# A change to a kernel

A Trainium2 kernel in Tile. Each change is traced through the code before it is run; then its result is given, and at the end why.

## The inputs

From the reference program:

~~~python
D_MODEL = 1024
BATCH = 1
SEQ = 2048
DEPTH = 1
CHUNK = 64
N_META = 16
Q_BLOCK = 128
D_MIX = D_MODEL
D_POOL = D_MIX // 2
POOL_WINDOWS = (2, 4, 8, 16)
N_POOL_GROUPS = len(POOL_WINDOWS)
POOL_GROUP = D_POOL // N_POOL_GROUPS
N_HEADS = 4
QK_NOPE = 128
QK_ROPE = 64
V_HEAD = 128
D_ATTN = N_HEADS * V_HEAD
Q_LORA = 256
KV_LORA = 128
ROPE_THETA = 10000.0
EPS = 1e-6
SPLIT_POINTS = (D_POOL, 2 * D_POOL, 2 * D_POOL + Q_LORA,
                2 * D_POOL + Q_LORA + KV_LORA,
                2 * D_POOL + Q_LORA + KV_LORA + QK_ROPE)
D_IN = 2 * D_POOL + Q_LORA + KV_LORA + QK_ROPE + D_ATTN
kernel_name = "hymba_pool_mla_hybrid"
_drawn_inputs = setup_inputs
def setup_inputs(seed: int = 0) -> dict:
    key = jax.random.key(seed)
    ks = jax.random.split(key, 16)
    f32 = jnp.float32
    def nrm(k, shape, scale):
        return jax.random.normal(k, shape, f32) * scale
    return {
        "x": nrm(ks[0], (BATCH, SEQ, D_MODEL), 1.0),
        "meta_tokens": nrm(ks[1], (N_META, D_MODEL), 1.0),
        "norm_g": 1.0 + nrm(ks[2], (DEPTH, D_MODEL), 0.02),
        "w_in": nrm(ks[3], (DEPTH, D_MODEL, D_IN), D_MODEL ** -0.5),
        "q_norm_g": 1.0 + nrm(ks[4], (DEPTH, Q_LORA), 0.02),
        "w_q_b": nrm(ks[5], (DEPTH, Q_LORA, N_HEADS * (QK_NOPE + QK_ROPE)), Q_LORA ** -0.5),
        "kv_norm_g": 1.0 + nrm(ks[6], (DEPTH, KV_LORA), 0.02),
        "w_kv_b": nrm(ks[7], (DEPTH, KV_LORA, N_HEADS * (QK_NOPE + V_HEAD)), KV_LORA ** -0.5),
        "pool_w": nrm(ks[8], (DEPTH, N_POOL_GROUPS, POOL_GROUP, POOL_GROUP), POOL_GROUP ** -0.5),
        "pool_scale": 1.0 + nrm(ks[9], (DEPTH, D_POOL), 0.02),
        "w_out": nrm(ks[10], (DEPTH, D_MIX, D_MODEL), D_MIX ** -0.5),
        "final_norm_g": 1.0 + nrm(ks[11], (D_MODEL,), 0.02),
    }
def setup_inputs(seed=0):
    import zlib
    import numpy as np
    out = dict(_drawn_inputs(seed))
    spreads = {}
    factors = {'meta_tokens': 5.875,
     'norm_g': 5.569,
     'q_norm_g': 8.0,
     'kv_norm_g': 8.0,
     'pool_scale': 8.0,
     'final_norm_g': 2.827}
    for name, (base, spread) in spreads.items():
        noise = np.random.default_rng([zlib.crc32(name.encode()), seed]).standard_normal(out[name].shape)
        drawn = base * np.exp(spread * noise) if base else spread * noise
        out[name] = __import__('jax').numpy.asarray(drawn.astype(out[name].dtype))
    for name, factor in factors.items():
        out[name] = (out[name] * factor).astype(out[name].dtype)
    return out
~~~

## The kernel

This version passes the check below. Parts that the changes do not touch are left out, as marked.

~~~python
from contextlib import ExitStack
import numpy as np
import concourse.bass as bass
import concourse.tile as tile
from concourse import mybir
from concourse.masks import make_identity
F32 = mybir.dt.float32
F32R = mybir.dt.float32r
F16 = mybir.dt.float16
I32 = mybir.dt.int32
AF = mybir.ActivationFunctionType
ALU = mybir.AluOpType
AX = mybir.AxisListType
P = 128
D = 1024
SEQ = 2048
META = 16
L = SEQ + META
H = 4
CH = 64
KT = D // P
NJ = (L + P - 1) // P
G = 256
NG = SEQ // G
EPS = 1e-6
ALPHA = float(192.0 ** -0.5)
WINDOWS = (2, 4, 8, 16)
SV = float(2.0 ** 8)
UNSCALE = float(2.0 ** -9)
LNP = float(14.0 * np.log(2.0))
LPOOL = (0, 1, 1, 1, 1)
KLO = 1024
PGT = 4
A_ROWS = (0, 0, 0, 1, 1, 1, 1, 1, 1, 1, 1, 1, 1)
A_LAG = 0
B1_LAG = 1
B2_LAG = 0
ATT1 = (2, 4, 2)
ATT2 = (4, 4, 7)
# ... lines 40 to 52 stand in the diff
PTM = 1
XLP = 5
LASTP = ((0, 512), (512, 256), (768, 256))
N_WARM = 18
UB = 2
RB = 1
# ... lines 59 to 68 stand in the diff
    for i in range(n):
        nc.tensor.matmul(ps[:, i * P:(i + 1) * P], lhsT=cols[:, i:i + 1].broadcast_to([P, P]), rhs=ident, start=True, stop=True)
    nc.vector.reduce_max(out=out, in_=ps[:, :n * P].rearrange("p (n q) -> p n q", n=n), axis=AX.X)
def power_scale(nc, mx, inv, sc, up):
    nc.vector.tensor_scalar(out=inv, in0=mx, scalar1=float(2.0 ** -60), scalar2=None, op0=ALU.max)
    iv, sv = inv.bitcast(I32), sc.bitcast(I32)
    nc.vector.tensor_scalar(out=iv, in0=iv, scalar1=0x7F800000, scalar2=None, op0=ALU.bitwise_and)
    nc.vector.tensor_scalar(out=sv, in0=iv, scalar1=-1.0, scalar2=float((254 + up) << 23), op0=ALU.mult, op1=ALU.add)
def hymba(tc, hT, hcat, tab, w_tok, w_m, w_out, wqT, wqr, wkT, wv, pool_w,
          gains, gkv, gfin, out):
# ... lines 79 to 81 left out
    def open_pool(name, bufs=1, side=None, space=None):
        kw = dict(name=name, bufs=bufs)
        if not space:
            kw["reuse_waits"] = "tile"
        if side:
            kw["side"] = side
        if space:
            kw["space"] = space
        cm = tc.tile_pool(**kw)
        return cm, cm.__enter__()
    def close_pool(cm):
        cm.__exit__(None, None, None)
    ps_cm, psp = open_pool("psp", space=PSUM)
    def bank(tag, name):
        return psp.tile([P, 512], F32, name=name, tag=tag, bufs=NS if tag == "s" else 8 - NS)
    dr_cm, drp = open_pool("drp", space=bass.MemoryType.DRAM)
    const_cm, cp = open_pool("const", side="left")
    zero = cp.tile([P, 256], F16, name="zero")
    nc.vector.memset(zero, 0.0)
    pz = bank("m", "pz")
    for i in range(N_WARM):
        nc.tensor.matmul(pz[:, :256], lhsT=zero[:, :P], rhs=zero, start=True, stop=True)
    ident = cp.tile([P, P], F32, name="ident")
    make_identity(nc, ident)
    expo = cp.tile([P, 2], F32, name="expo")
    nc.gpsimd.memset(expo, -0.5)
    inv2 = cp.tile([P, 2], F32, name="inv2")
    nc.gpsimd.memset(inv2[:, 0:1], 1.0 / 256.0)
    nc.gpsimd.memset(inv2[:, 1:2], 1.0 / 128.0)
    gains_t = cp.tile([P, KT + 2 + 1 + H], F32, name="gains_t")
    nc.scalar.dma_start(out=gains_t, in_=gains)
    gin_t, gq_t, gkv_t, psc_t = gains_t[:, 0:8], gains_t[:, 8:10], gains_t[:, 10:11], gains_t[:, 11:15]
    warm = cp.tile([P, 1], F32, name="warm")
    nc.scalar.activation(out=warm, in_=expo[:, 0:1], func=AF.Exp)
    psh_t = cp.tile([P, H], F32, name="psh_t")
    nc.vector.tensor_scalar(out=psh_t, in0=psc_t, scalar1=0.5, scalar2=None, op0=ALU.mult)
    rall = cp.tile([P, 18], F32, name="rall")
    nc.gpsimd.memset(rall, 1.0)
    gxs = cp.tile([P, KT], F32, name="gxs")
    ginv = cp.tile([P, 1], F32, name="ginv")
    wsc = cp.tile([P, 12], F32, name="wsc")
# ... lines 123 to 128 stand in the diff
    kx_cm, kx = open_pool("kx", side="right")
    khi = kx.tile([P, 2, 2, L - KLO], F32R, name="khi", tag="khi", bufs=1, padded_shape=[P, 2, 2, 1088])
    vh = kv.tile([P, NJ, P], F16, name="vh")
    vl = kv.tile([P, NJ, P], F16, name="vl")
    vc = kv.tile([P, NJ - 1, P], F16, name="vc")
    nc.gpsimd.memset(vc, 0.0)
    weh = kv.tile([P, 2, H, P], F32R, name="weh")
    wel = kv.tile([P, 2, H, P], F32R, name="wel")
    wrh = kv.tile([P, 2, G], F32R, name="wrh")
    wrl = kv.tile([P, 2, G], F32R, name="wrl")
# ... lines 139 to 142 left out
    q_cm, qp = open_pool("qp", side="left")
    att1_cm, att1 = open_pool("att1", side="left")
    a_cm, ap = open_pool("ph0", side="right")
    xb = {}
    def load_tile(j):
        c0 = j * P
        T = min(P, L - c0)
        raw = ap.tile([P, KT, P], F32, name=f"raw{j}", tag="raw", bufs=2)
        xb[j] = (T, raw)
        nc.sync.dma_start(out=raw[:, :, :T], in_=hT[:, :, c0:c0 + T])
    def load_rest(j):
        c0 = j * P
        T, raw = xb[j]
        xt = ap.tile([P, D], F32, name=f"xt{j}", tag="xt", bufs=2)
        nc.sync.dma_start(out=xt[:T], in_=hcat[c0:c0 + T, :])
        tb = ap.tile([P, 2, 64], F32, name=f"tb{j}", tag="tb", bufs=TBB)
        nc.sync.dma_start(out=tb[:T], in_=tab[c0:c0 + T].rearrange("t (a b) -> t a b", a=2))
        xb[j] = (T, raw, xt, tb)
    wth = ap.tile([P, KT, 448], F32R, name="wth")
    wtl = ap.tile([P, KT, 448], F32R, name="wtl")
    p0 = {}
    for j in range(4):
        p0[j] = (None, None, bank("s", f"tok{j}"))
        xb[j] = (P, None)
    for c in range(4):
        wpool, wtag, wbufs = ((ap, "xt", 2), (qp, "oh", 1), (ap, "xt", 2), (qp, "ol", 1))[c]
        wraw = wpool.tile([P, 2, 448], F32, name=f"wraw{c}", tag=wtag, bufs=wbufs, padded_shape=[P, 2, 512])
        xraw, xh0, xl0 = ((ap if c < 2 else qp).tile([P, 2, 512], d, name=f"{n}0_{c}", tag=t if c < 2 else t2, bufs=2)
                          for n, d, t, t2 in (("raw", F32, "raw", "qr"), ("xh", F32R, "xh", "qh"), ("xl", F32R, "xl", "ql")))
        for k0, k1 in ((0, 1), (1, 2)) if c == 0 else ((0, 2),):
            nc.sync.dma_start(out=wraw[:, k0:k1], in_=w_tok[:, 2 * c + k0:2 * c + k1])
            nc.sync.dma_start(out=xraw[:, k0:k1], in_=hT[:, 2 * c + k0:2 * c + k1, 0:512])
        for e in range(2):
            k = 2 * c + e
            nc.scalar.mul(out=wth[:, k], in_=wraw[:, e], mul=gin_t[:, k:k + 1])
            if k == 0:
                nc.vector.tensor_copy(out=xh0[:, e], in_=xraw[:, e])
            else:
                nc.scalar.copy(out=xh0[:, e], in_=xraw[:, e])
            nc.vector.scalar_tensor_tensor(out=wtl[:, k], in0=wraw[:, e], scalar=gin_t[:, k:k + 1],
                                           in1=f(wth[:, k]), op0=ALU.mult, op1=ALU.subtract)
            nc.vector.tensor_sub(out=xl0[:, e], in0=xraw[:, e], in1=f(xh0[:, e]))
            for i, j in [(i, j) for i in range(3) for j in range(4)] if k == 0 else [(i, j) for j in range(4) for i in range(3)]:
                js = slice(j * P, j * P + P)
                for a, w in (((xh0, wth), (xh0, wtl), (xl0, wth))[i],):
                    nc.tensor.matmul(p0[j][2][:, :448], lhsT=a[:, e, js], rhs=w[:, k], start=k + i == 0, stop=k == KT - 1 and i == 2)
# ... lines 189 to 199 left out
                cq[s] = cap.tile([P, 2, 512], F32, name=f"cq{s}", tag="ca", bufs=5)
# ... lines 201 to 203 left out
    def phase0(j):
        T, raw = xb[j]
        xh = ap.tile([P, KT, P], F32R, name=f"xh{j}", tag="xh", bufs=2)
        xl = ap.tile([P, KT, P], F32R, name=f"xl{j}", tag="xl", bufs=2)
        ps = bank("s", f"tok{j}")
        p0[j] = (xh, xl, ps)
        nc.scalar.copy(out=xh[:, :, :T], in_=raw[:, :, :T])
# ... lines 211 to 216 left out
    def post0(j):
        T, raw, xt, tb = xb.pop(j)
        ps = p0.pop(j)[2]
        r = rall[:T, j:j + 1]
        ss = ap.tile([P, 1], F32, name=f"ss{j}", tag="ss", bufs=3)
# ... lines 222 to 241 left out
        nc.scalar.mul(out=vh[:T, j], in_=u[:T, 256:384], mul=SV)
# ... lines 243 to 246 left out
        c0 = j * P
        for (s, r0, o2, n2) in cq_parts(c0, T):
            nc.vector.tensor_copy(out=cq[s][:, :, r0:r0 + n2], in_=pt[:, 0:2, o2:o2 + n2])
        for t, b0, b1 in ((klo, 0, KLO + META), (khi, KLO, L)):
# ... lines 251 to 259 left out
    def prep_attention():
# ... lines 261 to 270 left out
        nc.vector.tensor_scalar(out=gqa, in0=gq_t, scalar1=ALPHA, scalar2=None, op0=ALU.mult)
        nc.vector.tensor_scalar(out=gks, in0=gkv_t, scalar1=UNSCALE, scalar2=None, op0=ALU.mult)
        nc.vector.tensor_tensor(out=wk_r, in0=wk_r, in1=gk_bc.rearrange("p (o c) -> p o c", o=1).broadcast_to([P, H, P]), op=ALU.mult)
        for i in range(2):
            pw = bank("m", f"we{i}").rearrange("p (h c) -> p h c", h=H)
            for h in range(H):
                nc.tensor.matmul(pw[:, h], lhsT=wq_r[:, h, i * P:(i + 1) * P], rhs=wk_r[:, h], start=True, stop=True)
            nc.scalar.mul(out=weh[:, i], in_=pw, mul=gqa[:, i:i + 1])
            nc.vector.scalar_tensor_tensor(out=wel[:, i], in0=pw, scalar=gqa[:, i:i + 1], in1=f(weh[:, i]), op0=ALU.mult, op1=ALU.subtract)
            nc.scalar.mul(out=wrh[:, i], in_=wr_r[:, i], mul=gqa[:, i:i + 1])
            nc.vector.scalar_tensor_tensor(out=wrl[:, i], in0=wr_r[:, i], scalar=gqa[:, i:i + 1], in1=f(wrh[:, i]), op0=ALU.mult, op1=ALU.subtract)
        nc.scalar.mul(out=wvh, in_=wv_r, mul=gks[:, 0:1])
        nc.vector.scalar_tensor_tensor(out=wvl, in0=wv_r, scalar=gks[:, 0:1], in1=f(wvh), op0=ALU.mult, op1=ALU.subtract)
    qs = {}
    def qprep(g):
        c, o = cq[g // 2], (g % 2) * G
        ch = qp.tile([P, 2, G], F32R, name=f"ch{g}", tag="ch", bufs=1)
        cl = qp.tile([P, 2, G], F32R, name=f"cl{g}", tag="cl", bufs=1)
        nc.scalar.copy(out=ch, in_=c[:, :, o:o + G])
        nc.vector.tensor_sub(out=cl, in0=c[:, :, o:o + G], in1=f(ch))
# ... lines 291 to 293 left out
        for hp in range(2):
            ps = bank(QB, f"qa{g}_{hp}").rearrange("p (h c t) -> p h c t", h=2, c=4)
# ... lines 296 to 303 left out
            nc.scalar.copy(out=dst, in_=ps)
            nc.vector.tensor_sub(out=ql[:, :, 2 * hp:2 * hp + 2].rearrange("p c h t -> p h c t"), in0=ps, in1=f(dst))
        tb = qp.tile([P, 2, 2, 64], F32, name=f"qtb{g}", tag="qtb", bufs=1)
        nc.sync.dma_start(out=tb, in_=tab[META + g * G:META + (g + 1) * G].rearrange("(s t) (a b) -> t s a b", s=2, a=2))
        ps = bank(QB, f"qp{g}")
# ... lines 309 to 314 left out
        p5 = ps.rearrange("p (s h d) -> p s h d", s=2, h=H)
        ra = qp.tile([P, 2, H, 64], F32, name=f"qra{g}", tag="ch", bufs=1)
        rb = qp.tile([P, 2, H, 64], F32, name=f"qrb{g}", tag="cl", bufs=1)
        for s in range(2):
            p4, cos, sin = p5[:, s], tb[:, s, 0:1], tb[:, s, 1:2]
            nc.vector.tensor_tensor(out=ra[:, s], in0=p4, in1=cos.broadcast_to([P, H, 64]), op=ALU.mult)
            nc.vector.tensor_tensor(out=rb[:, s, :, 0:32], in0=p4[:, :, 32:64], in1=sin[:, :, 0:32].broadcast_to([P, H, 32]), op=ALU.mult)
            nc.vector.tensor_tensor(out=rb[:, s, :, 32:64], in0=p4[:, :, 0:32], in1=sin[:, :, 32:64].broadcast_to([P, H, 32]), op=ALU.mult)
            nc.gpsimd.tensor_tensor(out=ra[:, s], in0=ra[:, s], in1=rb[:, s], op=ALU.add)
        pt = bank(QB, f"qt{g}").rearrange("p (s j c t) -> p s j c t", s=2, j=2, c=2)
        for s in range(2):
            for j in range(2):
                nc.tensor.transpose(out=pt[:, s, j].rearrange("p c t -> p (c t)"), in_=ra[:, s, 2 * j:2 * j + 2].rearrange("p a b -> p (a b)"), identity=ident)
        for s in range(2):
            for e in range(2):
                dst = qr[:, 2 * s:2 * s + 2, e::2].rearrange("p c h t -> p h c t")
                src = pt[e * 64:(e + 1) * 64, s]
                nc.scalar.copy(out=dst[0:64], in_=src)
# ... lines 333 to 338 stand in the diff
        rs = rsum.pop(g)[0]
        ri = qp.tile([P, 8], F32, name=f"ri{g}", tag="ri", bufs=2)
        nc.vector.reciprocal(out=ri, in_=rs.rearrange("p c a -> p (c a)"))
        ps = bank("m", f"rt{g}")
        nc.tensor.transpose(out=ps[:8, :P], in_=ri, identity=ident)
        rt = qp.tile([8, P], F32, name=f"rt{g}", tag="rt", bufs=1)
        nc.scalar.copy(out=rt, in_=ps[:8, :P])
        rd_ = drp.tile([8, 2, CH], F32, name=f"rd{g}")
        nc.scalar.dma_start(out=rd_.rearrange("a h t -> a (h t)"), in_=rt)
        rbs[g] = rd_
    ring = {}
    def set_pages(*sets):
        for n, tag in enumerate(("p", "hl", "pt")):
            ring[tag] = [[(pool, cnts[n]) for pool, cnts in sets for _ in range(cnts[n])], 0]
    def page(tag, shape, dt, name):
# ... lines 354 to 357 left out
        return pool.tile(shape, dt, name=name, tag=tag, bufs=b, padded_shape=full)
    def scores(c, p):
        qh, ql, qr = qs[c // 4]
        cc = c % 4
        n = META + CH * (c + 1)
        pages, nb = [], 0
        for t, b0, b1 in ((klo, 0, n),) if n <= KLO + META else ((klo, 0, KLO), (khi, KLO, n)):
            nt = (b1 - b0 + P - 1) // P
            npg = (nt + PGT - 1) // PGT
            ends = [nt * (i + 1) // npg * P for i in range(npg)]
            for e0, e1 in zip([0] + ends[:-1], ends):
                e1 = min(e1, b1 - b0)
# ... lines 370 to 372 left out
                pages.append((b0 + e0, m, [(o, min(per, m - o), t, e0 + o, nb + i) for i, o in enumerate(range(0, m, per))]))
                nb += nk
        st = qp.tile([P, 16], F32, name=f"st{c}_{p}", tag="st", bufs=6)
        mx, sm = st[:, 0:nb], st[:, 5:5 + nb]
# ... lines 377 to 384 left out
        for _, _, blocks in pages:
            for o, w, kt, ko, bi in blocks:
                ps = bank("s", f"s{c}_{p}_{bi}")
                sl = slice(ko, ko + w)
                nc.tensor.matmul(ps[:, :w], lhsT=q(qh), rhs=kt[:, 0, 0, sl], start=True, stop=False)
                nc.tensor.matmul(ps[:, :w], lhsT=q(qh), rhs=kt[:, 1, 0, sl], start=False, stop=False)
                nc.tensor.matmul(ps[:, :w], lhsT=q(ql), rhs=kt[:, 0, 0, sl], start=False, stop=False)
                nc.tensor.matmul(ps[:, :w], lhsT=q(qr), rhs=kt[:, 0, 1, sl], start=False, stop=False)
                nc.tensor.matmul(ps[:, :w], lhsT=q(qr), rhs=kt[:, 1, 1, sl], start=False, stop=True)
                if nb > 1:
                    nc.vector.reduce_max(out=mx[:, bi:bi + 1], in_=ps[:, :w], axis=AX.X)
                else:
                    nc.vector.reduce_max(out=nm, in_=ps[:, :w], axis=AX.X, negate=True)
                pss.append(ps)
        if nb > 1:
            nc.vector.reduce_max(out=nm, in_=mx, axis=AX.X, negate=True)
        nc.vector.tensor_scalar(out=nb_, in0=nm, scalar1=LNP, scalar2=None, op0=ALU.add)
        for pg, (base, m, blocks) in enumerate(pages):
            tail = META if m % P == META else 0
            mf = m - tail
            ntp = (mf + P - 1) // P
            cols = 2 * ntp * P + (P if tail else 0)
            pr = page("p", [P, m], F32, f"p{c}_{p}_{pg}")
            hf = page("hl", [P, cols], F16, f"hl{c}_{p}_{pg}")
            hl = hf[:, :2 * ntp * P].rearrange("p (a n) -> p a n", a=2)
            sp = hf[:, 2 * ntp * P:].rearrange("p (a n) -> p a n", a=4)
            if tail:
                nc.gpsimd.memset(sp, 0.0)
            elif ntp * P > m:
                nc.gpsimd.memset(hl[:, :, m:], 0.0)
            for o, w, _, _, bi in blocks:
                nc.scalar.activation(out=pr[:, o:o + w], in_=pss[bi][:, :w], func=AF.Exp, bias=nb_,
                                     accum_out=sm[:, bi:bi + 1] if nb > 1 else tot)
                sl = slice(o, min(o + w, mf))
                nc.scalar.copy(out=hl[:, 0, sl], in_=pr[:, sl])
                eng = nc.gpsimd if LPOOL[bi] else nc.vector
                eng.tensor_tensor(out=hl[:, 1, sl], in0=pr[:, sl], in1=hl[:, 0, sl], op=ALU.subtract)
            if tail:
                pe = pr[:, mf:m].rearrange("p (o n) -> p o n", o=1)
                nc.scalar.copy(out=sp[:, 0:2, :tail], in_=pe.broadcast_to([P, 2, tail]))
# ... lines 425 to 431 stand in the diff
        if rsum[g][1] == 8:
            recips(g)
    og = {}
    attn = {}
    def pv(c):
        g = c // 4
        if g not in og:
            og[g] = [qp.tile([P, H, 4, CH], F32R, name=f"oh{g}", tag="oh", bufs=1),
                     qp.tile([P, H, 4, CH], F32R, name=f"ol{g}", tag="ol", bufs=1), 0]
        oh, ol, _ = og[g]
        ps = bank("m", f"o{c}")
        pgs = pts.pop(c)
        ops = []
        for t0, nt, tail, pt in pgs:
            ops += [(v[:, t0 + t], pt[:, :, a + t]) for t in range(nt) for (v, a) in ((vh, 0), (vh, nt), (vl, 0))]
            if tail:
                ops.append((vc[:, t0 + nt - 1], pt[:, :, 2 * nt]))
        for i, (v, x) in enumerate(ops):
            nc.tensor.matmul(ps[:, :2 * P], lhsT=v, rhs=x, start=i == 0, stop=i == len(ops) - 1)
        src = ps[:, :2 * P].rearrange("p (h t) -> p h t", h=H)
        nc.scalar.copy(out=oh[:, :, c % 4], in_=src)
# ... lines 453 to 457 left out
    def vproj(g):
        oh, ol, _ = og.pop(g)
        pool = cab[0] if g >= 5 else cap
        t = pool.tile([P, H, G], F32, name=f"at{g}", tag="ca", bufs=3 if g >= 5 else 5)
        rd_ = rbs.pop(g).rearrange("(c a) h t -> a h c t", a=2)
        rb = [qp.tile([P, 2, 4, CH], F32, name=f"rb{g}_{p}", tag=("ch", "cl")[p], bufs=1) for p in range(2)]
        for p in range(2):
            for h in range(2):
                nc.scalar.dma_start(out=rb[p][:, h], in_=rd_[p, h].partition_broadcast(P))
        for hp in range(2):
            ps = bank("m", f"av{g}_{hp}")
            for h2 in range(2):
                h = 2 * hp + h2
                for i, (w, x) in enumerate(((wvh, oh), (wvl, oh), (wvh, ol))):
                    nc.tensor.matmul(ps[:, h2 * G:(h2 + 1) * G], lhsT=w[:, h], rhs=x[:, h].rearrange("p c t -> p (c t)"), start=i == 0, stop=i == 2)
            nc.vector.tensor_tensor(out=t[:, 2 * hp:2 * hp + 2].rearrange("p h t -> p (h t)"), in0=ps,
                                    in1=rb[hp].rearrange("p h c t -> p (h c t)"), op=ALU.mult)
        attn[g] = t
    pend = []
    def step(c, p, lag):
        scores(c, p)
        if p == 1:
            pend.append(c)
            while len(pend) > lag:
                pv(pend.pop(0))
    def flush():
        while pend:
# ... lines 485 to 558 stand in the diff
        for k in range(KT):
            for (a, x) in ((wh, xh), (wl, xh), (wh, xl)):
                nc.tensor.matmul(ps[:, :n - sk], lhsT=a[:, k], rhs=x[:, k, sk:n], start=e == 0, stop=e == 3 * KT - 1)
                e += 1
        return ps
    def pool_in(g, i, ps):
        n = SUBS[i][1]
# ... lines 566 to 572 stand in the diff
            lo += stp
            dst = c1.tile([P, 16 + n], F32, name=f"w{i}_{g}_{q}", tag="win", bufs=2, padded_shape=[P, 288])
            nc.vector.tensor_add(out=dst[:, lo:16 + n], in0=src[:, lo:16 + n], in1=src[:, lo - stp:16 + n - stp])
            src = dst
            stp *= 2
        t0 = 16 + n - G
        pl = c1.tile([P, G], F32, name=f"pl{i}_{g}", tag="th", bufs=2)
        nc.vector.scalar_tensor_tensor(out=pl, in0=src[:, t0:16 + n], scalar=1.0 / WINDOWS[g], in1=u[:, t0:16 + n],
                                       op0=ALU.mult, op1=ALU.subtract)
        plh = c1.tile([P, G], F32R, name=f"plh{i}_{g}", tag="plh", bufs=2)
        pll = c1.tile([P, G], F32R, name=f"pll{i}_{g}", tag="pll", bufs=1)
        nc.scalar.copy(out=plh, in_=pl)
        nc.vector.tensor_sub(out=pll, in0=pl, in1=f(plh))
        return plh, pll
# ... lines 587 to 597 stand in the diff
        pwh, pwl = cw["pw"]
        ps = bank("m", f"pm{i}_{g}")
        for e, (w, x) in enumerate(((pwh, plh), (pwl, plh), (pwh, pll))):
# ... lines 601 to 618 stand in the diff
        pw4 = pw_r.rearrange("p (g d) -> p g d", g=H)
# ... lines 620 to 676 stand in the diff
    posted = 0
    for j in range(4, NJ):
        load_tile(j)
        phase0(j)
        for i in range(posted, posted + POSTS.get(j, 1)):
            post0(i)
            load_rest(i + 2)
            posted += 1
# ... lines 685 to 697 left out
        for _ in range(per_tile.get(j, 0)):
            step(*rows.pop(0), A_LAG)
    gmx = qp.tile([P, 4], F32, name="gmx", tag="ri", bufs=2, padded_shape=[P, 8])
    nc.vector.tensor_reduce(out=gmx[:, 0:1], in_=gin_t, axis=AX.X, op=ALU.max, apply_absolute_value=True)
    spread_max(nc, bank("m", "gmx"), gmx, 1, ident, gmx[:, 1:2])
    power_scale(nc, gmx[:, 1:2], gmx[:, 2:3], gmx[:, 3:4], XSC)
    nc.vector.tensor_scalar(out=ginv, in0=gmx[:, 2:3], scalar1=float(2.0 ** -XSC), scalar2=None, op0=ALU.mult)
    nc.vector.tensor_scalar(out=gxs, in0=gin_t, scalar1=gmx[:, 3:4], scalar2=None, op0=ALU.mult)
    rt = qp.tile([18, P], F32, name="rt", tag="rt", bufs=1)
    prt = bank("m", "prt")
    nc.tensor.transpose(out=prt[:18, :P], in_=rall, identity=ident)
    nc.scalar.copy(out=rt, in_=prt[:18, :P])
    rd = drp.tile([18 * P], F32, name="rd")
    nc.scalar.dma_start(out=rd.rearrange("(a b) -> a b", b=P), in_=rt)
    close_pool(a_cm)
    cb_cm, cbp = open_pool("cab", side="right")
    cab.append(cbp)
    att3_cm, att3 = open_pool("att3", side="left")
    att2_cm, att2 = open_pool("att2", side="right")
    set_pages((att1, ATT1), (att2, ATT2), (att3, ATT3))
    while rows:
# ... lines 719 to 725 stand in the diff
        for p in range(2):
            step(c, p, B1_LAG if not c1 else B2_LAG)
        if c == CLOSE:
            flush()
# ... lines 730 to 794 stand in the diff
    close_pool(mx_cm)
    close_pool(ca_cm)
    close_pool(const_cm)
    close_pool(dr_cm)
    close_pool(ps_cm)
def rope_constants():
    a = np.arange(32, dtype=np.float32) / np.float32(32)
    inv = np.float32(1.0) / (10000.0 ** a.astype(np.float64)).astype(np.float32)
    ang = (np.arange(L, dtype=np.float32)[:, None] * inv[None, :]).astype(np.float64)
    c, s = np.cos(ang).astype(np.float32), np.sin(ang).astype(np.float32)
    return np.ascontiguousarray(np.concatenate([c, c, -s, s], axis=1))
def layout(x, meta_tokens, norm_g, w_in, q_norm_g, w_q_b, kv_norm_g, w_kv_b,
           pool_w, pool_scale, w_out, final_norm_g):
    A = lambda v: np.ascontiguousarray(np.asarray(v))
    x, meta_tokens = A(x), A(meta_tokens)
    hcat = A(np.concatenate([meta_tokens, x[0]], axis=0))
# ... lines 811 to 813 left out
    wm = np.concatenate([w_in[:, :1024], w_in[:, 1472:1984]], axis=1)
    return {
        "hT": A(hcat.T.reshape(KT, P, L).transpose(1, 0, 2)),
        "hcat": hcat,
        "tab": rope_constants(),
        "w_tok": A(w_in[:, 1024:1472].reshape(KT, P, 448).transpose(1, 0, 2)),
        "w_m": A(wm.reshape(KT, P, 12, P).transpose(2, 1, 0, 3).reshape(12, P, D)),
        "w_out": A(A(w_out)[0].reshape(KT, P, D).transpose(1, 0, 2)),
# ... lines 822 to 826 left out
        "gains": A(np.concatenate([A(norm_g)[0].reshape(KT, P).T, A(q_norm_g)[0].reshape(2, P).T,
                                   A(kv_norm_g)[0].reshape(1, P).T, A(pool_scale)[0].reshape(H, P).T], axis=1)),
        "gkv": A(A(kv_norm_g)[0]),
        "gfin": A(final_norm_g),
    }
def kernel(x, meta_tokens, norm_g, w_in, q_norm_g, w_q_b, kv_norm_g, w_kv_b,
           pool_w, pool_scale, w_out, final_norm_g):
    import concourse.bacc as bacc
    from concourse.bass_utils import run_bass_kernel_spmd
    arrays = layout(x, meta_tokens, norm_g, w_in, q_norm_g, w_q_b, kv_norm_g, w_kv_b,
                    pool_w, pool_scale, w_out, final_norm_g)
# ... lines 838 to 840 left out
    out = nc.dram_tensor("out_dram", (SEQ, D), F32, kind="ExternalOutput").ap()
# ... lines 842 to 844 left out
    return r.results[0]["out_dram"].reshape(1, SEQ, D)
~~~

## The check

Each version is built for the chip and then run in the instruction-level simulator with its race detector on. The run must end, and the outputs must be finite and agree with the reference within bounds. A version can fail by a data race, a semaphore race, a deadlock, NaN or inf, wrong values, a read of memory that it has not written, or a refusal by the build. The simulator fills memory that was never written with NaN and refuses most reads of bytes that still belong to an earlier tile. Tile gives a tile its slot at its first write; tiles of one tag take their slots in the order in which the code first writes them, while other ready work may be reordered; a deadlock over slots is found when the kernel is built. The race detector takes semaphore waits and drains, with what follows from them, as order. Queue order serves between TensorE's matmuls and transposes, except in the row-tile case below; on another engine it does not order a compute instruction's write after an earlier compute instruction's read, whatever the distance. It also counts as data races, when nothing orders them, two engines on one PSUM bank and 32-partition quadrant, reads included; two matmuls from different row tiles of one tiling mode into one bank and quadrant; and two Pool instructions in which different Q7 cores both read or both write the same 16 partitions, the cores being counted from each operand's start partition. A wait on an engine's compute instruction covers its earlier compute instructions. Most reads of SBUF or PSUM bytes last written under another tensor's name are refused, padding included.

## Change 1, to the kernel above

~~~diff
--- before.py
+++ after.py
@@ -40,13 +40,11 @@
 ATT3 = (1, 1, 1)
 NS = 6
 QB = "m"
-FILL = {9: 1, 8: 1, 12: 1, 13: 2, 10: 1}
-WPIECE = 512
+FILL = {13: 1, 12: 1, 11: 1, 10: 1, 9: 1, 8: 1}
 XSC = 9
 WSC = 14
 ORDER = (5, 6, 7, 4)
 QG0 = 14
-WRB = 2
 TBB = 2
 VCB = 8
 VCE = 'ppv'
@@ -59,10 +57,12 @@
 Q0_AT = 6
 Q1_AT = 7
 POSTS = {4: 1, 5: 2, 6: 2}
-XPRE = (1, 2)
 QAT = {22: 6, 26: 7, 30: 4, 19: 3, 15: 2}
 CLOSE = 17
-C1_AT = 15
+TAIL = """a3 b3 a4 03 13 b4 a5 04 b5 o0 05 o1 x2 14 o2 15 o3 x3 20 o4 21 o5 o6 22 o7 g 23 p0 24 25 q0 x4
+          p1 30 q1 p2 31 q2 32 p3 33 q3 34 35 p4 x5 40 q4 41 p5 42 q5 43 p6 44 q6 45 p7 x6 50 q7 51 p8 52 q8 53 p9 54 q9 55
+          p10 x7 60 q10 61 p11 62 q11 63 64 65 70 71 72 p12 73 q12 p13 74 75 q13 p14 q14 p15 q15"""
+PREP = {17: 'a0', 16: 'b0 x0', 15: 'a1', 14: 'b1 a2', 13: 'b2', 12: 'x1'}
 def f(ap):
     return ap.bitcast(F32)
 def spread_max(nc, ps, cols, n, ident, out):
@@ -123,6 +123,7 @@
     winv = cp.tile([P, 12], F32, name="winv")
     whalf = cp.tile([P, 12], F32, name="whalf")
     psi = cp.tile([P, H], F32, name="psi")
+    wmx = cp.tile([P, 12], F32, name="wmx")
     ca_cm, cap = open_pool("ca", side="left")
     kv_cm, kv = open_pool("kv", side="left")
     klo = kv.tile([P, 2, 2, KLO + META], F32R, name="klo")
@@ -333,6 +334,7 @@
                 nc.vector.tensor_sub(out=dst[64:128], in0=src, in1=f(dst[0:64]))
         qs[g] = (qh, ql, qr)
     pts = {}
+    last_tr = [None]
     rsum = {}
     rbs = {}
     def recips(g):
@@ -425,7 +427,7 @@
                 nc.vector.tensor_sub(out=sp[:, 2, :tail], in0=pr[:, mf:m], in1=sp[:, 0, :tail])
             if p == 0:
                 pts.setdefault(c, []).append((base // P, ntp, tail, page("pt", [P, 2, cols // P, P], F16, f"pt{c}_{pg}")))
-            nc.sync.dma_start_transpose(out=pts[c][pg][3][:, p], in_=hf)
+            last_tr[0] = nc.sync.dma_start_transpose(out=pts[c][pg][3][:, p], in_=hf).ins
         if nb > 1:
             nc.vector.reduce_sum(out=tot, in_=sm, axis=AX.X)
         rsum[g][1] += 1
@@ -485,74 +487,64 @@
             pv(pend.pop(0))
     SUBS = [(0, 272)] + [(272 + 256 * i, 256) for i in range(7)]
     MORDER = (0, 4, 1, 5, 2, 6, 3, 7, 8, 9, 10, 11)
-    PASSES = ((0, 1), (2, 3, 4, 5, 6, 7))
     cpools = []
-    cnt = {"wr": 0, "wh": 0, "wl": 0}
-    xs, xpairs, wts, mixg = {}, {}, {}, {}
-    def wtile(tag, cols, dt, name):
-        n = cnt[tag]
-        cnt[tag] += 1
-        b = WRB if tag == "wr" else 2
-        pool = cpools[0 if len(cpools) == 1 or n % 4 < b else 1]
-        b = (WRB if pool is cpools[0] else 4 - WRB) if tag == "wr" else 2
-        return pool.tile([P, cols], dt, name=name, tag=tag, bufs=b, padded_shape=[P, 1088 if tag == "wr" else D])
-    def big(slot, name, dt, n):
-        if slot == 0:
-            t = kx.tile([P, n], dt, name=name, tag="khi", bufs=1, padded_shape=[P, 4352 * (2 if dt == F16 else 1)])
-        else:
-            pool = cpools[0] if slot == 1 else cpools[1]
-            t = pool.tile([P, n], dt, name=name, tag=f"y{slot}", bufs=1, padded_shape=[P, 4096 * (2 if dt == F16 else 1)])
-        return t
+    cnt = [0]
+    xs, wts, wos, mixg = {}, {}, {}, {}
+    cw = {}
+    def raw(cols, name):
+        n = cnt[0]
+        cnt[0] += 1
+        pool, b = (cpools[0], 2) if len(cpools) == 1 or n % 3 < 2 else (cpools[1], 1)
+        return pool.tile([P, cols], F32, name=name, tag="wr", bufs=b, padded_shape=[P, 1088])
     def load_x(i):
         o, n = SUBS[i]
-        if i // 2 not in xpairs:
-            xpairs[i // 2] = big(i // 2, f"x{i // 2}", F16, 2 * KT * (SUBS[i][1] + SUBS[i + 1][1]))
-        at = 0 if i % 2 == 0 else 2 * KT * SUBS[i - 1][1]
-        xp = xpairs[i // 2][:, at:at + 2 * KT * n].rearrange("p (a k t) -> p a k t", a=2, k=KT)
-        xh, xl = xp[:, 0], xp[:, 1]
-        rbc = cw["pool"].tile([P, n], F32, name=f"rbc{i}", tag="rbc", bufs=2, padded_shape=[P, 272])
+        if "x" not in cw:
+            cw["x"] = kx.tile([P, 2, 4352], F16, name="xx", tag="khi", bufs=1, padded_shape=[P, 2, 4352])
+        x = cw["x"][:, i % 2, :2 * KT * n].rearrange("p (a k t) -> p a k t", a=2, k=KT)
+        xh, xl = x[:, 0], x[:, 1]
+        rbc = cw["pool"].tile([P, n], F32, name=f"rbc{i}", tag="rbc", bufs=1, padded_shape=[P, 272])
         nc.scalar.dma_start(out=rbc, in_=rd[o:o + n].partition_broadcast(P))
         for k0 in (0, 4):
-            raw = wtile("wr", 4 * n, F32, f"yr{i}_{k0}").rearrange("p (k t) -> p k t", k=4)
-            nc.sync.dma_start(out=raw, in_=hT[:, k0:k0 + 4, o:o + n])
+            xr = raw(4 * n, f"yr{i}_{k0}").rearrange("p (k t) -> p k t", k=4)
+            nc.sync.dma_start(out=xr, in_=hT[:, k0:k0 + 4, o:o + n])
             for k in range(k0, k0 + 4):
-                nc.vector.scalar_tensor_tensor(out=raw[:, k - k0], in0=raw[:, k - k0], scalar=gxs[:, k:k + 1], in1=rbc,
+                nc.vector.scalar_tensor_tensor(out=xr[:, k - k0], in0=xr[:, k - k0], scalar=gxs[:, k:k + 1], in1=rbc,
                                                op0=ALU.mult, op1=ALU.mult)
             for k in (k0, k0 + 2):
-                nc.scalar.copy(out=xh[:, k:k + 2], in_=raw[:, k - k0:k - k0 + 2])
-                nc.gpsimd.tensor_tensor(out=xl[:, k:k + 2], in0=raw[:, k - k0:k - k0 + 2], in1=xh[:, k:k + 2], op=ALU.subtract)
+                nc.scalar.copy(out=xh[:, k:k + 2], in_=xr[:, k - k0:k - k0 + 2])
+                nc.gpsimd.tensor_tensor(out=xl[:, k:k + 2], in0=xr[:, k - k0:k - k0 + 2], in1=xh[:, k:k + 2], op=ALU.subtract)
         xs[i] = (xh, xl)
-    def load_w(ps_, *ms):
-        wrs = []
-        for m in ms:
-            wr = wtile("wr", D, F32, f"wr{ps_}_{m}")
+    def load_w(pi):
+        for e in range(2):
+            m = MORDER[2 * pi + e]
+            wr = raw(D, f"wr{m}")
             nc.sync.dma_start(out=wr, in_=w_m[m])
-            wrs.append(wr)
-        if ps_ == 0:
-            mx = cw["pool"].tile([P, 4], F32, name=f"wmx{ms[0]}", tag="wmx", bufs=2)
-            for e, wr in enumerate(wrs):
-                nc.vector.tensor_reduce(out=mx[:, e:e + 1], in_=wr, axis=AX.X, op=ALU.max, apply_absolute_value=True)
-            spread_max(nc, bank("m", f"wmx{ms[0]}"), mx, 2, ident, mx[:, 2:4])
-            for e, m in enumerate(ms):
-                c = slice(m, m + 1)
-                power_scale(nc, mx[:, 2 + e:3 + e], winv[:, c], wsc[:, c], WSC)
-                nc.vector.tensor_scalar(out=winv[:, c], in0=winv[:, c], scalar1=ginv, scalar2=float(2.0 ** -WSC), op0=ALU.mult, op1=ALU.mult)
-                nc.vector.tensor_scalar(out=whalf[:, c], in0=winv[:, c], scalar1=0.5, scalar2=None, op0=ALU.mult)
-                if 4 <= m < 8:
-                    nc.vector.tensor_tensor(out=psi[:, m - 4:m - 3], in0=psh_t[:, m - 4:m - 3], in1=winv[:, c], op=ALU.mult)
-        for m, wr in zip(ms, wrs):
-            wh = wtile("wh", D, F16, f"wh{ps_}_{m}")
-            wl = wtile("wl", D, F16, f"wl{ps_}_{m}")
-            sc = wsc[:, m:m + 1]
-            for o in range(0, D, WPIECE):
-                sl = slice(o, o + WPIECE)
-                nc.scalar.mul(out=wh[:, sl], in_=wr[:, sl], mul=sc)
-                nc.vector.scalar_tensor_tensor(out=wl[:, sl], in0=wr[:, sl], scalar=sc, in1=wh[:, sl], op0=ALU.mult, op1=ALU.subtract)
-            wts[(ps_, m)] = (wh.rearrange("p (k c) -> p k c", k=KT), wl.rearrange("p (k c) -> p k c", k=KT))
-    def mproj(ps_, m, i):
+            wp = cpools[0 if pi < 3 else 1].tile([P, 2, D], F16, name=f"w{m}")
+            nc.scalar.activation(out=wp[:, 1], in_=wr, func=AF.Abs, accum_out=wmx[:, 2 * pi + e:2 * pi + e + 1])
+            wts[m] = (wr, wp, 2 * pi + e)
+    def scale_w(pi):
+        sl = slice(2 * pi, 2 * pi + 2)
+        spread_max(nc, bank("m", f"wmx{pi}"), wmx[:, sl], 2, ident, wsc[:, sl])
+        power_scale(nc, wsc[:, sl], winv[:, sl], wsc[:, sl], WSC)
+        nc.vector.tensor_scalar(out=winv[:, sl], in0=winv[:, sl], scalar1=ginv, scalar2=float(2.0 ** -WSC), op0=ALU.mult, op1=ALU.mult)
+        nc.vector.tensor_scalar(out=whalf[:, sl], in0=winv[:, sl], scalar1=0.5, scalar2=None, op0=ALU.mult)
+        if pi < 4:
+            nc.vector.tensor_tensor(out=psi[:, pi:pi + 1], in0=psh_t[:, pi:pi + 1], in1=winv[:, 2 * pi + 1:2 * pi + 2], op=ALU.mult)
+        for e in range(2):
+            m = MORDER[2 * pi + e]
+            wr, wp, at = wts[m]
+            sc = wsc[:, at:at + 1]
+            a, b = slice(0, 512), slice(512, 1024)
+            nc.scalar.mul(out=wp[:, 0, a], in_=wr[:, a], mul=sc)
+            nc.vector.scalar_tensor_tensor(out=wp[:, 1, a], in0=wr[:, a], scalar=sc, in1=wp[:, 0, a], op0=ALU.mult, op1=ALU.subtract)
+            nc.scalar.mul(out=wr[:, b], in_=wr[:, b], mul=sc)
+            nc.scalar.copy(out=wp[:, 0, b], in_=wr[:, b])
+            nc.gpsimd.tensor_tensor(out=wp[:, 1, b], in0=wr[:, b], in1=wp[:, 0, b], op=ALU.subtract)
+            wts[m] = (wp[:, 0].rearrange("p (k c) -> p k c", k=KT), wp[:, 1].rearrange("p (k c) -> p k c", k=KT), at)
+    def mproj(m, i):
         o, n = SUBS[i]
         sk = n - G if m >= 4 else 0
-        wh, wl = wts[(ps_, m)]
+        wh, wl, _ = wts[m]
         xh, xl = xs[i]
         ps = bank("s", f"mp{i}_{m}")
         e = 0
@@ -566,7 +558,7 @@
         c1, carry = cw["pool"], cw["carry"]
         u = c1.tile([P, 16 + n], F32, name=f"u{i}_{g}", tag="u", bufs=2, padded_shape=[P, 288])
         nc.gpsimd.tensor_copy(out=u[:, 0:16], in_=carry[:, g])
-        nc.scalar.mul(out=u[:, 16:16 + n], in_=ps[:, :n], mul=winv[:, g:g + 1])
+        nc.scalar.mul(out=u[:, 16:16 + n], in_=ps[:, :n], mul=winv[:, 2 * g:2 * g + 1])
         nc.gpsimd.tensor_copy(out=carry[:, g], in_=u[:, n:n + 16])
         src, lo, stp = u, 0, 1
         for q in range(g + 1):
@@ -587,11 +579,11 @@
     def gate(m, i, ps):
         gt = cw["pool"].tile([P, G], F32, name=f"gt{i}_{m}", tag="gt", bufs=3)
         th = cw["pool"].tile([P, G], F32, name=f"th{i}_{m}", tag="th", bufs=2)
-        nc.scalar.activation(out=th, in_=ps[:, :G], func=AF.Tanh, scale=whalf[:, m:m + 1])
+        nc.scalar.activation(out=th, in_=ps[:, :G], func=AF.Tanh, scale=whalf[:, wts[m][2]:wts[m][2] + 1])
         if m < 8:
             nc.vector.scalar_tensor_tensor(out=gt, in0=th, scalar=1.0, in1=ps[:, :G], op0=ALU.add, op1=ALU.mult)
         else:
-            nc.scalar.mul(out=gt, in_=ps[:, :G], mul=winv[:, m:m + 1])
+            nc.scalar.mul(out=gt, in_=ps[:, :G], mul=winv[:, wts[m][2]:wts[m][2] + 1])
             nc.vector.scalar_tensor_tensor(out=gt, in0=th, scalar=1.0, in1=gt, op0=ALU.add, op1=ALU.mult)
         return gt
     def pool_out(g, i, plh, pll, gt):
@@ -601,18 +593,14 @@
             nc.tensor.matmul(ps[:, :G], lhsT=w[:, g], rhs=x, start=e == 0, stop=e == 2)
         nc.vector.scalar_tensor_tensor(out=mixg[i][:, g], in0=ps[:, :G], scalar=psi[:, g:g + 1],
                                        in1=gt, op0=ALU.mult, op1=ALU.mult)
-    cw = {}
     def pre_c(pool):
         cpools.append(pool)
         cw["pool"] = pool
         cw["carry"] = pool.tile([P, H, 16], F32, name="carry")
         nc.gpsimd.memset(cw["carry"], 0.0)
-        for i in PASSES[0]:
-            mixg[i] = pool.tile([P, H, G], F32, name=f"mix{i}")
-        load_x(0)
-        load_w(0, *MORDER[0:2])
-        load_x(1)
-        pw_r = wtile("wr", H * P, F32, "pw_r")
+    def load_pw():
+        pool = cw["pool"]
+        pw_r = raw(H * P, "pw_r")
         nc.sync.dma_start(out=pw_r, in_=pool_w)
         pwh = pool.tile([P, H, P], F32R, name="pwh")
         pwl = pool.tile([P, H, P], F32R, name="pwl")
@@ -620,57 +608,80 @@
         nc.scalar.copy(out=pwh, in_=pw4)
         nc.vector.tensor_sub(out=pwl, in0=pw4, in1=f(pwh))
         cw["pw"] = (pwh, pwl)
-    wos = {}
-    WOSLOT = (0, 4, 1, 2)
-    def load_wo(kp):
-        t = big(WOSLOT[kp], f"wo{kp}", F32R, 4096).rearrange("p (a e n) -> p a e n", a=2, e=2)
-        for e in range(2):
-            k = 2 * kp + e
-            wr = wtile("wr", D, F32, f"wor{k}")
-            nc.sync.dma_start(out=wr, in_=w_out[:, k])
-            nc.scalar.copy(out=t[:, 0, e], in_=wr)
-            nc.vector.tensor_sub(out=t[:, 1, e], in0=wr, in1=f(t[:, 0, e]))
-            wos[k] = (t[:, 0, e], t[:, 1, e])
+    def load_wo(k):
+        t = cpools[1].tile([P, 2, D], F32R, name=f"wo{k}")
+        wr = raw(D, f"wor{k}")
+        nc.sync.dma_start(out=wr, in_=w_out[:, k])
+        nc.scalar.copy(out=t[:, 0], in_=wr)
+        nc.vector.tensor_sub(out=t[:, 1], in0=wr, in1=f(t[:, 0]))
+        wos[k] = (t[:, 0], t[:, 1])
     delayed = []
-    def run_pass(ps_):
-        subs = PASSES[ps_]
-        for pi in range(0, len(MORDER), 2):
-            m0, m1 = MORDER[pi], MORDER[pi + 1]
-            for n, i in enumerate(subs):
-                if i not in xs:
-                    load_x(i)
-                if (ps_, m0) not in wts:
-                    load_w(ps_, m0, m1)
-                if n == len(subs) // 2 and pi + 2 < len(MORDER):
-                    load_w(ps_, MORDER[pi + 2], MORDER[pi + 3])
-                q0 = mproj(ps_, m0, i)
-                if m0 < 4:
-                    pls = pool_in(m0, i, q0)
-                else:
-                    g0 = gate(m0, i, q0)
-                g1 = gate(m1, i, mproj(ps_, m1, i))
-                while delayed:
-                    pool_out(*delayed.pop())
-                if m0 < 4:
-                    delayed.append((m0, i, *pls, g1))
-                else:
-                    t = attn[i]
-                    for m, gt in ((m0, g0), (m1, g1)):
-                        nc.gpsimd.tensor_tensor(out=t[:, m - 8], in0=t[:, m - 8], in1=gt, op=ALU.mult)
-                if ps_ == 0 and pi == 2 * XPRE[n]:
-                    load_x(2 + n)
-                if ps_ == 0 and pi == len(MORDER) - 2 and n == 0:
-                    load_w(1, *MORDER[0:2])
-                if ps_ == 1:
-                    if pi == 0 and n < 4:
-                        if n + 4 not in xs:
-                            load_x(n + 4)
-                    if n == 3 and pi in (4, 6):
-                        load_wo(pi // 2 - 2)
-                    if pi == len(MORDER) - 2 and n in (1, 3):
-                        load_wo(2 + n // 2)
-            del wts[(ps_, m0)], wts[(ps_, m1)]
-            yield
+    def pair(i, pi):
+        m0, m1 = MORDER[2 * pi], MORDER[2 * pi + 1]
+        if i not in mixg:
+            mixg[i] = cpools[i % 3 // 2].tile([P, H, G], F32, name=f"mix{i}", tag="mix", bufs=1 if i % 3 == 2 else 2)
+        q0 = mproj(m0, i)
+        if m0 < 4:
+            pls = pool_in(m0, i, q0)
+        else:
+            g0 = gate(m0, i, q0)
+        g1 = gate(m1, i, mproj(m1, i))
+        while delayed:
+            pool_out(*delayed.pop())
+        if m0 < 4:
+            delayed.append((m0, i, *pls, g1))
+        else:
+            t = attn[i]
+            for m, gt in ((m0, g0), (m1, g1)):
+                nc.gpsimd.tensor_tensor(out=t[:, m - 8], in0=t[:, m - 8], in1=gt, op=ALU.mult)
+    mhl = {}
+    def op_prep(t):
+        mh = cpools[1].tile([P, KT, P], F32R, name=f"mh{t}", tag="mh", bufs=2)
+        if t % 2 == 0 or t < 3:
+            ml = cpools[1].tile([P, KT, P], F32R, name=f"ml{t}", tag="ml", bufs=1)
+        else:
+            if "ml" not in cw:
+                cw["ml"] = cap.tile([P, KT, P], F32R, name="ml_odd", tag="ca", bufs=5)
+            ml = cw["ml"]
+        a = attn[t // 2][:, :, (t % 2) * P:(t % 2 + 1) * P]
+        m = mixg[t // 2][:, :, (t % 2) * P:(t % 2 + 1) * P]
+        nc.scalar.copy(out=mh[:, 0:4], in_=m)
+        nc.scalar.copy(out=mh[:, 4:8], in_=a)
+        nc.gpsimd.tensor_tensor(out=ml[:, 0:4], in0=m, in1=f(mh[:, 0:4]), op=ALU.subtract)
+        nc.vector.tensor_sub(out=ml[:, 4:8], in0=a, in1=f(mh[:, 4:8]))
+        xr = raw(D, f"xr{t}")
+        nc.sync.dma_start(out=xr, in_=hcat[META + t * P:META + (t + 1) * P, :])
+        mhl[t] = (mh, ml, xr)
+    def op(t):
+        mh, ml, xr = mhl.pop(t)
+        gf = cw["gf"]
+        ss = cpools[1].tile([P, 6], F32, name=f"oss{t}", tag="oss", bufs=3)
+        pieces = ((0, 512), (512, 512)) if t < SEQ // P - 1 else LASTP
+        for hf, (c0, w) in enumerate(pieces):
+            ps = bank("s", f"op{t}_{hf}")
+            sl = slice(c0, c0 + w)
+            i = 0
+            for k in range(KT):
+                wh, wl = wos[k]
+                for (x, y) in ((mh, wh), (mh, wl), (ml, wh)):
+                    nc.tensor.matmul(ps[:, :w], lhsT=x[:, k], rhs=y[:, sl], start=i == 0, stop=i == 3 * KT - 1)
+                    i += 1
+            nc.vector.tensor_add(out=xr[:, sl], in0=ps[:, :w], in1=xr[:, sl])
+            sq = cpools[1].tile([P, 512], F16, name=f"osq{t}_{hf}", tag="osq", bufs=1)
+            nc.scalar.activation(out=sq[:, :w], in_=xr[:, sl], func=AF.Square, scale=1.0 / 32.0, accum_out=ss[:, hf:hf + 1])
+        nc.vector.reduce_sum(out=ss[:, 4:5], in_=ss[:, 0:len(pieces)], axis=AX.X)
+        nc.gpsimd.tensor_scalar(out=ss[:, 4:5], in0=ss[:, 4:5], scalar1=EPS, scalar2=None, op0=ALU.add)
+        nc.gpsimd.tensor_tensor(out=ss[:, 5:6], in0=ss[:, 4:5], in1=expo[:, 0:1], op=ALU.pow)
+        if t < SEQ // P - 1:
+            nc.vector.scalar_tensor_tensor(out=xr, in0=xr, scalar=ss[:, 5:6], in1=gf, op0=ALU.mult, op1=ALU.mult)
+            nc.sync.dma_start(out=out[t * P:(t + 1) * P, :], in_=xr)
+        else:
+            nc.vector.tensor_tensor(out=xr[:, 512:], in0=xr[:, 512:], in1=gf[:, 512:], op=ALU.mult)
+            nc.vector.scalar_tensor_tensor(out=xr[:, :512], in0=xr[:, :512], scalar=ss[:, 5:6], in1=gf[:, :512],
+                                           op0=ALU.mult, op1=ALU.mult)
+            nc.sync.dma_start(out=out[t * P:(t + 1) * P, :512], in_=xr[:, :512])
+            nc.scalar.mul(out=xr[:, 512:], in_=xr[:, 512:], mul=ss[:, 5:6])
+            nc.scalar.dma_start(out=out[t * P:(t + 1) * P, 512:], in_=xr[:, 512:])
     set_pages((att1, ATT1))
     rows = [(c, p) for c in range(8) for p in range(2)]
     per_tile = {j: v for j, v in zip(range(4, 17), A_ROWS)}
@@ -719,7 +730,7 @@
         step(*rows.pop(0), A_LAG)
     seq = [c for g in ORDER + (3, 2) for c in range(4 * g + 3, 4 * g - 1, -1)]
     c1 = None
-    fill = run_pass(0)
+    fill = [(0, 0), (0, 1), (0, 2), (1, 0), (1, 1), (1, 2)]
     for c in seq:
         if c in QAT:
             qprep(QAT[c])
@@ -730,65 +741,32 @@
             close_pool(att2_cm)
             set_pages((att1, ATT1), (att3, ATT3))
             c1_cm, c1 = open_pool("c1", side="right")
-        if c == C1_AT:
             pre_c(c1)
+        for u in PREP.get(c, "").split():
+            {"a": load_w, "b": scale_w, "x": load_x}[u[0]](int(u[1]))
+            if u == "b0":
+                load_pw()
         for _ in range(FILL.get(c, 0)):
-            next(fill)
+            pair(*fill.pop(0))
     flush()
     close_pool(att3_cm)
     close_pool(att1_cm)
     close_pool(q_cm)
     close_pool(kv_cm)
     mx_cm, mxp = open_pool("mixp", side="left")
-    for i in range(2, NG):
-        mixg[i] = mxp.tile([P, H, G], F32, name=f"mix{i}")
-    c2_cm, c2 = open_pool("c2", side="right")
-    cpools += [c2, mxp]
-    for _ in fill:
-        pass
-    gf = mxp.tile([P, D], F32, name="gf", tag="gf", bufs=1)
-    nc.scalar.dma_start(out=gf, in_=gfin.partition_broadcast(P))
-    for _ in run_pass(1):
-        pass
-    for t in range(SEQ // P):
-        xr = wtile("wr", D, F32, f"xr{t}")
-        nc.sync.dma_start(out=xr, in_=hcat[META + t * P:META + (t + 1) * P, :])
-        mh = c2.tile([P, D], F32R, name=f"mh{t}", tag="mh", bufs=2).rearrange("p (k t) -> p k t", k=KT)
-        ml = c2.tile([P, D], F32R, name=f"ml{t}", tag="ml", bufs=2).rearrange("p (k t) -> p k t", k=KT)
-        a = attn[t // 2][:, :, (t % 2) * P:(t % 2 + 1) * P]
-        m = mixg[t // 2][:, :, (t % 2) * P:(t % 2 + 1) * P]
-        nc.scalar.copy(out=mh[:, 0:4], in_=m)
-        nc.scalar.copy(out=mh[:, 4:8], in_=a)
-        nc.gpsimd.tensor_tensor(out=ml[:, 0:4], in0=m, in1=f(mh[:, 0:4]), op=ALU.subtract)
-        nc.vector.tensor_sub(out=ml[:, 4:8], in0=a, in1=f(mh[:, 4:8]))
-        ss = c2.tile([P, 6], F32, name=f"oss{t}", tag="oss", bufs=3)
-        pieces = ((0, 512), (512, 512)) if t < SEQ // P - 1 else LASTP
-        for hf, (c0, w) in enumerate(pieces):
-            ps = bank("s", f"op{t}_{hf}")
-            sl = slice(c0, c0 + w)
-            i = 0
-            for k in range(KT):
-                wh, wl = wos[k]
-                for (x, y) in ((mh, wh), (mh, wl), (ml, wh)):
-                    nc.tensor.matmul(ps[:, :w], lhsT=x[:, k], rhs=y[:, sl], start=i == 0, stop=i == 3 * KT - 1)
-                    i += 1
-            nc.vector.tensor_add(out=xr[:, sl], in0=ps[:, :w], in1=xr[:, sl])
-            sq = mxp.tile([P, 512], F32, name=f"osq{t}_{hf}", tag="osq", bufs=1)
-            nc.scalar.activation(out=sq[:, :w], in_=xr[:, sl], func=AF.Square, scale=1.0 / 32.0, accum_out=ss[:, hf:hf + 1])
-        nc.vector.reduce_sum(out=ss[:, 4:5], in_=ss[:, 0:len(pieces)], axis=AX.X)
-        nc.gpsimd.tensor_scalar(out=ss[:, 4:5], in0=ss[:, 4:5], scalar1=EPS, scalar2=None, op0=ALU.add)
-        nc.gpsimd.tensor_tensor(out=ss[:, 5:6], in0=ss[:, 4:5], in1=expo[:, 0:1], op=ALU.pow)
-        if t < SEQ // P - 1:
-            nc.vector.scalar_tensor_tensor(out=xr, in0=xr, scalar=ss[:, 5:6], in1=gf, op0=ALU.mult, op1=ALU.mult)
-            nc.sync.dma_start(out=out[t * P:(t + 1) * P, :], in_=xr)
+    cpools.append(mxp)
+    while fill:
+        pair(*fill.pop(0))
+    for u in TAIL.split():
+        if u[0] == "g":
+            cw["gf"] = mxp.tile([P, D], F32, name="gf")
+            nc.scalar.dma_start(out=cw["gf"], in_=gfin.partition_broadcast(P))
+        elif u[0] in "pq":
+            {"p": op_prep, "q": op}[u[0]](int(u[1:]))
+        elif u[0] in "abxo":
+            {"a": load_w, "b": scale_w, "x": load_x, "o": load_wo}[u[0]](int(u[1:]))
         else:
-            nc.vector.tensor_tensor(out=xr[:, 512:], in0=xr[:, 512:], in1=gf[:, 512:], op=ALU.mult)
-            nc.vector.scalar_tensor_tensor(out=xr[:, :512], in0=xr[:, :512], scalar=ss[:, 5:6], in1=gf[:, :512],
-                                           op0=ALU.mult, op1=ALU.mult)
-            nc.sync.dma_start(out=out[t * P:(t + 1) * P, :512], in_=xr[:, :512])
-            nc.scalar.mul(out=xr[:, 512:], in_=xr[:, 512:], mul=ss[:, 5:6])
-            nc.scalar.dma_start(out=out[t * P:(t + 1) * P, 512:], in_=xr[:, 512:])
-    close_pool(c2_cm)
+            pair(int(u[0]), int(u[1]))
     close_pool(c1_cm)
     close_pool(cb_cm)
     close_pool(kx_cm)
~~~

### Trace

1. The diff, hunk by hunk.
   - Constants: `FILL` becomes six single units, `WPIECE`, `WRB`, `XPRE` and `C1_AT` go, and `TAIL` and `PREP` appear.
   - Const pool: a new `wmx` [P,12].
   - Transposes: `last_tr[0]` stores `.ins`.
   - Weights: `wtile`/`big` become `raw` (tag `wr`); `load_w`/`scale_w` keep twelve resident `w{m}` tiles, and column indices become positions in `MORDER`.
   - x: one tile `xx` on tag `khi` with two halves; `rbc` drops to one buffer.
   - `mix` becomes a ring of 2+1, `wo{k}` are eight tiles, `pair`, `op_prep` and `op` replace `run_pass` and the final loop, and an odd `ml` takes tag `ca`.
   - Driver: `pre_c(c1)` moves to c = 17, `c2` goes, and `TAIL` is interpreted.

2. `wmx` and the scale. `nc.scalar.activation(out=wp[:, 1], in_=wr, func=AF.Abs, accum_out=...)` stores a row sum instead of a maximum. Each weight row has 1024 values of about 1/32, so the sum is about 25 to 27. `power_scale` gives 2^(14-4) = 1024. The largest weight then becomes about 150 and a typical one 32, with a residue near 0.01. Both fit F16: the subnormal step 6e-8 is tiny beside 32. No overflow and no useful loss.
   The inverse is consistent: `winv` holds 2^e times `ginv` times 2^-14. Abs is one of the cheap functions in every table set, by the Trainium skill's ScalarE page. The scratch in `wp[:, 1]` is overwritten wholly, by columns `a` on Vector and `b` on GpSimd.

3. Aliasing in `power_scale(nc, wsc[:, sl], winv[:, sl], wsc[:, sl], WSC)`: is `mx` overwritten early? `inv` is computed from `mx` first and `sv` is written last, from `iv`. Closed. The integer fields are pure exponents: (268-131)<<23 is exact in fp32.

4. Index change. `MORDER` is 0,4,1,5,2,6,3,7,8..11. Position 2g holds m = g, which `pool_in` reads as `winv[:, 2 * g:2 * g + 1]`. Position 2pi+1 holds m = 4+pi for pi < 4, which `psi` uses. Gates use `wts[m][2]`, which `scale_w` preserves as `at`. All agree.

5. x halves. Does `xx` take the slot of `khi` while scores still read it? `khi` is used when n > 1040, that is c >= 16. The order is 23..20, 27..24, 31..28, 19..16, 15..8. `PREP` runs after the two `step` calls, so `x0` at c = 16 follows the last `khi` read in the code. Size: 2·4352·2 = 17408 bytes, equal to 4·1088·4.
   Half reuse: x2 follows 05, x3 follows 15, x4 follows 25, x5 follows 35, x6 follows 45, x7 follows 55. Each overwrites a half whose readers are already traced on the same tile, so Tile orders the write after them.

6. Pairs against preparation. c = 13 runs b2 then (0,0); c = 12 loads x1 then (0,1); c = 11 (0,2); c = 10, 9, 8 run (1,0) to (1,2). In `TAIL`, b3 precedes 03, b4 precedes 04 and b5 precedes 05. The carry per group goes 0,1,2,… for every g. `load_pw` runs at b0, before any `pool_out`.

7. `raw` slots. Until x1 there are two slots: a0 takes 0,1; pw 2; x0 3,4; a1 5,6; a2 7,8; x1 9,10. Each `a` is scaled before the next needs its slots, as `14: 'b1 a2'` shows.
   Afterwards n % 3 == 2 goes to `mixp`. a3 is 11 (mixp), 12; a4 is 13, 14; a5 is 15, 16. b3, b4 and b5 each fall before the next `a`.
   `op_prep` holds a slot until its `op`. p0 = 29 is in mixp, x4 = 30, 31. p4 = 35 is in mixp while x5 = 36, 37 use c1. p7 = 40 in c1: x6 = 41 goes to mixp and 42 takes the slot of 39, whose q6 is done. p10 = 45 in c1: x7 = 46 takes the slot of 43 (q8 done), 47 the slot of 44 (q9 done). p11 = 48 follows q10 in `TAIL`, which frees the slot of 45. No cycle.

8. `mix` ring. Tiles 0,1,3,4,6,7 use two slots of c1; 2 and 5 use one of mixp. mix3 is first written in unit 31, when p1 has read mix0. mix4 is first written in 41, after p3. mix5 follows p5, mix6 follows p7, mix7 follows p9. Completeness: p4 comes after 24 (which flushes 23) and 25; p14 after 74 and 75. Closed.

9. `pll` has one buffer, and `pool_in` of the next pair is written before the delayed `pool_out` reads the old one. Does this stop the build? The old `pool_out` needs old `plh`, `pll`, `gt`, a bank and, for g = 0, the `mix` slot of step 8. It does not depend on the new `pll`, so it can be scheduled while the new write waits. `gt` needs at most three live tiles, at (i,4), and has `bufs=3`. No cycle.

10. `ml_odd` on `ca`. The tag carries cq0..3, at0, at1, at4, at3, at2 over five slots, then `ml_odd`. Its first write is in p3. Tile at0 is last read by p1, which comes earlier, so one slot is free; at1, read in p3, is not needed. The test `t < 3` serves exactly this. Later p and q alternate, so one `ml` per pool suffices; mh has two. Size 8·128·4 = 4096 equals the `ca` slot.

11. Space at the end, in bytes.
    - c1: w 24576, wr 8704, carry 256, mix 8192, rbc 1088, u and win 4608, th 2048, plh 2048, pll 1024, gt 3072, pw 4096: 59712. Formerly 60864.
    - mixp: wr 4352, w 24576, mix 4096, wo 65536, mh 8192, ml 4096, oss 96, osq 1024, gf 4096: 116064. Formerly c2 plus mixp was 82528 + 30720 = 113248.
    - With const about 1664, ca 20480, kx 17408, cab 12288: 227616, against 225888 before, a growth of 1728. The active size is 229376, which leaves 1760. The usual 16 KiB scratch cannot be reserved in full here, since 225888 already exceeds 212992; how much is reserved lies in lines left out. A reservation above 1760 would refuse the build, so this stays a modest risk. `wmx` also adds at most 64 bytes to earlier phases.

12. Pool stack. Left: mixp above ca after att3, att1, q and kv close. Right: c1 above cab and kx, closed in that order. `pre_c(c1)` lies inside the `c == CLOSE` block, so `cpools[0]` exists before a0; `cpools.append(mxp)` precedes a3 and every use of `cpools[1]`.

13. Engine rules and the rest. GpSimd touches only SBUF in the new lines; `wl`-style subtractions read `wr` and `wp`. F16 `osq` is scratch, while its accumulator stays fp32 in `ss`. wo0..7 and `g` precede q0. Tiles without a tag are separated by name, which six simultaneously live `mix{i}` tiles required before. `last_tr` is only stored and nothing reads it in the printed lines.

14. Weighing. Numerics, slot rings, write-before-read order and engine operands close. The riskiest new access is `ml_odd` in the `ca` ring, closed by `if t % 2 == 0 or t < 3`. The remaining doubt is the SBUF total of step 11, then an unseen use of a removed name. The forecast is a pass.

Verdict before the run: it passes the check (chance of passing: 78 in 100).

### Result

The version passed the check.

## Why change 1 passed

A near version deadlocked:

~~~text
DeadlockException: Deadlock detected!
Tile ml_odd_7448 (needed by I-7451, InstTensorTensor from kernel.py::650) is waiting for a slot of tag 'ca' of pool 'ca' (bufs=5); all of that tag's slots are held by at0_1543, at1_2021, at2_6254, at3_5561, at4_4885.
Tile rbc6_8736 (needed by I-8737, InstDMACopy from kernel.py::506) is waiting for a slot of tag 'rbc' of pool 'c1' (bufs=1); all of that tag's slots are held by rbc5_8085.
Tile yr5_0_8087 (needed by I-8088, InstDMACopy from kernel.py::509) is waiting for a slot of tag 'wr' of pool 'c1' (bufs=2); all of that tag's slots are held by xr2_7590, xr3_7807.
[cut]
~~~

From that version to this one:

~~~diff
--- before.py
+++ after.py
@@ -638,5 +638,5 @@
     def op_prep(t):
         mh = cpools[1].tile([P, KT, P], F32R, name=f"mh{t}", tag="mh", bufs=2)
-        if t % 2 == 0:
+        if t % 2 == 0 or t < 3:
             ml = cpools[1].tile([P, KT, P], F32R, name=f"ml{t}", tag="ml", bufs=1)
         else:
~~~

The easiest place to break is the slot that `ml_odd` takes in tag `ca`, whose five slots hold at0, at1, at4, at3 and at2 by then. A slot frees only when every access of its tile is done, and at0 is read last by `op_prep(1)`, in `nc.vector.tensor_sub(out=ml[:, 4:8], in0=a, ...)`.

With `if t % 2 == 0 or t < 3`, t = 1 takes its `ml` from `cpools[1]`, so at0 can be freed. `ml_odd` is then first written in `op_prep(3)`, after `p1` in `TAIL`, and needs none of the tiles that `p3` itself reads.

The near version had only `t % 2 == 0`, so t = 1 made `ml_odd`. Its first write, I-7451, an InstTensorTensor, is the GpSimd subtraction into `ml[:, 0:4]`, and the message shows all five slots held. The only tile close to release was at0, and its last reader writes `ml_odd`: the tile waits for at0, and at0 waits for a write into the tile. The message names the holders; the reader is taken from the code. The rbc6 and yr5_0 waits are likely consequences, since yr5_0 waits on xr2 and xr3, whose `op` calls come after the blocked `p1` in `TAIL`. The deciding rule, that a tile gets its slot at its first write, comes from the check's text.

On a chip. No chip run of this version is shown, and a pass in the simulator leaves that open.

The trace in hindsight. Step 10 decided it: it put at0's last read in `p1` and the first write of `ml_odd` in `p3`, and tied both to `t < 3`; the near version's message bears this out. Step 7's slot numbers recount, p0 = 29, p4 = 35, p10 = 45 and p11 = 48 included, and so do step 11's sums of 59712 and 116064 bytes. Step 11 rested partly on left-out lines: an unprinted scratch size. The result settles that the space fits, that no removed name is still needed, and that the single `pll` and `rbc` buffers cause no cycle.

To carry over. When a new tile joins an existing tag whose slots are full, find the last reader of the tile whose slot it must take, and check that this reader does not itself write the new tile.
